# A change to a kernel

A Trainium2 kernel in Tile for eight cores. Each change is traced through the code before it is run; then its result is given, and at the end why.

## The inputs

From the reference program:

~~~python
D_MODEL = 4096
BATCH = 1
SEQ = 256
DEPTH = 1
HEAD_DIM = 128
N_SB_HEADS = 16
N_DIL_HEADS = 16
SB_WIDTH = N_SB_HEADS * HEAD_DIM
DIL_WIDTH = N_DIL_HEADS * HEAD_DIM
MIX_WIDTH = SB_WIDTH + DIL_WIDTH
SPLIT_SIZES = (SB_WIDTH, SB_WIDTH, SB_WIDTH, SB_WIDTH, DIL_WIDTH, DIL_WIDTH, DIL_WIDTH, DIL_WIDTH)
IN_COLS = sum(SPLIT_SIZES)
SPLIT_POINTS = tuple(sum(SPLIT_SIZES[:i + 1]) for i in range(len(SPLIT_SIZES) - 1))
Q_BLOCK = 128
DIL_PAIRS = ((128, 1), (512, 4), (2048, 16))
ALIBI_MAX_BIAS = 8.0
EPS = 1e-6
kernel_name = 'hybrid_stickbreak_dilated_block'
_drawn_inputs = setup_float32
def setup_float32(seed: int = 0) -> dict:
    key = jax.random.key(0)
    ks = jax.random.split(key, 10)
    x = jax.random.normal(ks[0], (BATCH, SEQ, D_MODEL), jnp.float32)
    c = jax.random.normal(ks[1], (BATCH, D_MODEL), jnp.float32)
    w_ada = jax.random.normal(ks[2], (DEPTH, D_MODEL, 3 * D_MODEL), jnp.float32) * D_MODEL ** -0.5
    b_ada = 0.01 * jax.random.normal(ks[3], (DEPTH, 3 * D_MODEL), jnp.float32)
    g_norm = 1.0 + 0.1 * jax.random.normal(ks[4], (DEPTH, D_MODEL), jnp.float32)
    w_in = jax.random.normal(ks[5], (DEPTH, D_MODEL, IN_COLS), jnp.float32) * D_MODEL ** -0.5
    g_sb = 1.0 + 0.1 * jax.random.normal(ks[6], (DEPTH, SB_WIDTH), jnp.float32)
    g_dil = 1.0 + 0.1 * jax.random.normal(ks[7], (DEPTH, DIL_WIDTH), jnp.float32)
    w_out = jax.random.normal(ks[8], (DEPTH, MIX_WIDTH, D_MODEL), jnp.float32) * MIX_WIDTH ** -0.5
    g_final = 1.0 + 0.1 * jax.random.normal(ks[9], (D_MODEL,), jnp.float32)
    return {'x': x, 'c': c, 'w_ada': w_ada, 'b_ada': b_ada, 'g_norm': g_norm,
            'w_in': w_in, 'g_sb': g_sb, 'g_dil': g_dil, 'w_out': w_out, 'g_final': g_final}
def setup_float32(seed=0):
    import zlib
    import numpy as np
    out = dict(_drawn_inputs(seed))
    spreads = {}
    factors = {'b_ada': 4.867}
    for name, (base, spread) in spreads.items():
        noise = np.random.default_rng([zlib.crc32(name.encode()), seed]).standard_normal(out[name].shape)
        drawn = base * np.exp(spread * noise) if base else spread * noise
        out[name] = jnp.asarray(drawn.astype(out[name].dtype))
    for name, factor in factors.items():
        out[name] = (out[name] * factor).astype(out[name].dtype)
    return out
def setup_inputs():
    return {k: jnp.asarray(v).astype(jnp.bfloat16) for k, v in setup_float32(0).items()}
~~~

## The kernel

This version passes the check below. Parts that the changes do not touch are left out, as marked.

~~~python
import math
import numpy as np
import concourse.bass as bass
from concourse import mybir
from concourse.libnrt import PhysicalAddress, get_dma_mask_from_physical, logical_to_physical_core_id
NCORES = 8
D = 4096
S = 256
KT = D // 128
EPS = 1e-6
F32 = mybir.dt.float32
BF16 = mybir.dt.bfloat16
AF = mybir.ActivationFunctionType
ALU = mybir.AluOpType
GROUP = [list(range(NCORES))]
AXES = ("core_a", "core_b", "hbm")
def input_shard_spec():
    return {
        "g_sb": (None, AXES),
        "g_dil": (None, AXES),
        "w_out": (None, None, AXES),
        "g_final": (AXES,),
    }
def _constants():
    import ml_dtypes
    i = np.arange(128)
    ntri = -(i[:, None] >= i[None, :]).astype(np.float64)
    return np.concatenate([np.eye(128), ntri], axis=1).astype(ml_dtypes.bfloat16)
def _key_counts():
    import ml_dtypes
    dist = np.arange(S)[:, None] - np.arange(S)[None, :]
    mult = ((dist >= 0) & (dist <= 128)).astype(int)
    for r in (4, 16):
        mult = mult + ((dist >= 0) & (dist % r == 0))
    return np.concatenate([mult[0:128, 0:128], mult[128:256]], axis=1).astype(ml_dtypes.bfloat16)
def _slopes():
    s = -(2.0 ** (-8.0 * np.arange(1, 17) / 16)).astype(np.float32)
    return np.ascontiguousarray(np.broadcast_to(s.reshape(NCORES, 1, 2), (NCORES, 128, 2)))
def kernel(tc, ins, outs):
    nc = tc.nc
# ... lines 41 to 43 left out
    w_out, g_final = ins["w_out"], ins["g_final"]
    const_d = nc.inline_tensor(_constants(), name="const_bf")
    count_d = nc.inline_tensor(_key_counts(), name="key_counts")
    slope_d = nc.inline_tensor(_slopes(), name="slopes")
    with (
        tc.sbuf_pool(name="const", bufs=1) as cp,
        tc.sbuf_pool(name="wts", bufs=21) as wp,
        tc.sbuf_pool(name="work", bufs=2) as wk,
        tc.psum_pool(name="pj", bufs=3) as pj,
        tc.psum_pool(name="pa", bufs=2) as pa,
        tc.psum_pool(name="pm", bufs=3) as pm,
    ):
        xr = cp.tile([128, 2, D], BF16, name="xr")
        def load_x(eng, rt, lo):
            eng.dma_start(out=xr[:, rt, lo:lo + 2048], in_=x[0, rt * 128:(rt + 1) * 128, lo:lo + 2048])
        crow = cp.tile([32, 128], BF16, name="crow")
        nc.sync.dma_start(out=crow[:], in_=c[0, :].rearrange("(a b) -> a b", b=128))
        cst = cp.tile([128, 640], BF16, name="cst")
        nc.sync.dma_start(out=cst[:, 0:256], in_=const_d[:, :])
        load_x(nc.scalar, 0, 0)
        load_x(nc.scalar, 0, 2048)
        nc.scalar.preload_act_table_set("natural_log_exp_and_others")
        load_x(nc.sync, 1, 0)
        load_x(nc.sync, 1, 2048)
        pid_s = nc.sync.partition_id()
        pid_g = nc.gpsimd.partition_id()
        ident, ntri = cst[:, 0:128], cst[:, 128:256]
        nones, mean, neg = cst[:, 256:384], cst[:, 384:512], cst[:, 512:640]
        nc.gpsimd.memset(nones, -1.0)
        nc.gpsimd.memset(mean, 1.0 / 128)
        vec = cp.tile([108, 128], BF16, name="vec")
        bias = cp.tile([128, 768], F32, name="bias")
        count = cp.tile([128, 384], BF16, name="count")
        slope = cp.tile([128, 2], F32, name="slope")
        dist = cp.tile([128, 384], F32, name="dist")
        base = cp.tile([128, 384], F32, name="base")
        nc.gpsimd.dma_start(out=vec[0:64, :], in_=b_ada[0, 0:8192].rearrange("(a b) -> a b", b=128))
        nc.gpsimd.dma_start(out=vec[64:96, :], in_=g_norm[0, :].rearrange("(a b) -> a b", b=128))
        nc.gpsimd.dma_start(out=vec[96:98, :], in_=g_sb[0, :].rearrange("(a b) -> a b", b=128))
        nc.gpsimd.dma_start(out=vec[98:100, :], in_=g_dil[0, :].rearrange("(a b) -> a b", b=128))
        nc.gpsimd.dma_start(out=vec[104:108, :], in_=g_final[:].rearrange("(a b) -> a b", b=128))
        nc.gpsimd.dma_start(
            out=vec[100:104, :],
            in_=b_ada[0, bass.ds(pid_g * 512 + 8192, 512)].rearrange("(a b) -> a b", b=128),
        )
        nc.gpsimd.dma_start(out=slope[:], in_=slope_d[bass.ds(pid_g, 1), :, :].rearrange("a p f -> (a p) f"))
        nc.gpsimd.iota(dist[:, 0:128], [[-1, 128]], base=0, channel_multiplier=1, allow_small_or_imprecise_dtypes=True)
        nc.gpsimd.iota(dist[:, 128:384], [[-1, 256]], base=128, channel_multiplier=1, allow_small_or_imprecise_dtypes=True)
        nc.gpsimd.tensor_scalar(out=neg, in0=ntri, scalar1=1e30, scalar2=None, op0=ALU.mult)
        def late_loads():
            d = nc.sync.dma_start(out=count[:], in_=count_d[:, :])
            tc.add_manual_dep(
                d.ins, stream[-2].ins.name,
                mybir.DependencyInfo(mybir.DependencyClass.Sync, mybir.DependencyReason.DATA),
                reason="bounded DMA queue",
            )
        xs = cp.tile([128, 2, 512], BF16, name="xs")
        ones32 = cp.tile([128, 1], F32, name="ones32")
        nc.vector.memset(ones32[:], 1.0)
        ones_col = cp.tile([128, 1], BF16, name="ones_col")
        nc.vector.memset(ones_col[:], 1.0)
        eps = cp.tile([128, 1], F32, name="eps")
        nc.vector.memset(eps[:], EPS)
        warm = cp.tile([128, 1], F32, name="warm")
        nc.scalar.activation(out=warm[:], in_=eps[:], func=AF.Ln)
        stream = []
        def wload(src, name, pieces=1):
            t = wp.tile([128, 8 * 256], BF16, name=name, tag="w")
            w = t[:].rearrange("p (k f) -> p k f", f=src.shape[-1])
            n = src.shape[1] // pieces
            for i in range(0, src.shape[1], n):
                d = nc.sync.dma_start(out=w[:, i:i + n, :], in_=src[:, i:i + n, :])
                depth = {1: 3, 2: 4, 4: 8}[pieces]
                if len(stream) >= depth:
                    tc.add_manual_dep(
                        d.ins, stream[-depth].ins.name,
                        mybir.DependencyInfo(mybir.DependencyClass.Sync, mybir.DependencyReason.DATA),
                        reason="bounded DMA queue",
                    )
                stream.append(d)
            return w
        mod_off = (pid_s >> 2) * (D - 1024) + pid_s * 256
        def load_mod(quarter, q4):
            return wload(
                w_ada[0, q4 * 1024:(q4 + 1) * 1024, bass.ds(mod_off + quarter * 1024, 256)].rearrange(
                    "(k p) f -> p k f", p=128
                ), f"ada{quarter}{q4}",
            )
        def load_gate(q8):
            return wload(
                w_ada[0, q8 * 512:(q8 + 1) * 512, bass.ds(pid_s * 512 + 2 * D, 512)].rearrange(
                    "(k p) f -> p k f", p=128
                ), f"gate{q8}", 2,
            )
        def load_in(group, q4, pieces=1):
            return wload(
                w_in[0, q4 * 1024:(q4 + 1) * 1024, bass.ds(pid_s * 256 + group * 2048, 256)].rearrange(
                    "(k p) f -> p k f", p=128
                ), f"win{group}{q4}", pieces,
            )
        def load_out(q8, pieces=2):
            return wload(
                w_out[0, q8 * 512:(q8 + 1) * 512, :].rearrange("(k p) f -> p k f", p=128), f"wout{q8}", pieces,
            )
        order = tc.manual_schedule(engines={mybir.EngineType.PE, mybir.EngineType.Activation, mybir.EngineType.DVE, mybir.EngineType.Pool})
        order.__enter__()
        cs = cp.tile([128, 32], BF16, name="cs")
        csf = cp.tile([128, 32], F32, name="csf")
        ident32 = cp.tile([128, 128], F32, name="ident32")
        order_in = (1, 0, 2, 3, 5, 4, 7, 6)
        win, wmod = {}, {}
        for q4 in range(4):
            wmod[0, q4] = load_mod(0, q4)
        sq = cp.tile([128, D], BF16, name="sq", tag="ys")
        sq2 = cp.tile([128, 1024], BF16, name="sq2", tag="yd")
        ss = cp.tile([128, 2, 6], F32, name="ss")
        rs = cp.tile([128, 2], F32, name="rs")
        diag = cp.tile([128, 2, 128], BF16, name="diag")
        hT = cp.tile([128, KT, S], BF16, name="hT", tag="hT")
        def squares_act(rt, i, lo, n):
            nc.scalar.activation(
                out=sq[:, 0:n], in_=xr[:, rt, lo:lo + n], func=AF.Square, accum_out=ss[:, rt, i:i + 1]
            )
        def squares_dve(rt, i, lo, n):
            return nc.vector.tensor_tensor_reduce(
                out=sq2[:, 0:n], in0=xr[:, rt, lo:lo + n], in1=xr[:, rt, lo:lo + n], scale=1.0, scalar=0.0,
                op0=ALU.mult, op1=ALU.add, accum_out=ss[:, rt, i:i + 1],
            )
        def rms(rt, n):
            r1 = rs[:, rt:rt + 1]
            nc.vector.tensor_reduce(out=r1, in_=ss[:, rt, 0:n], axis=mybir.AxisListType.X, op=ALU.add)
            nc.scalar.activation(out=r1, in_=r1, func=AF.Ln, scale=1.0 / D, bias=eps[:])
            nc.scalar.activation(out=r1, in_=r1, func=AF.Exp, scale=-0.5)
            nc.vector.tensor_scalar(out=diag[:, rt, :], in0=ident, scalar1=r1, scalar2=None, op0=ALU.mult)
        def transpose_x(rt, g):
            pool, tag = ((pa, "a"), (pj, "j"))[g % 2]
            tp = pool.tile([128, 4, 128], F32, name="tp", tag=tag)
            for j in range(4):
                kt = g * 4 + j
                nc.tensor.matmul(
                    tp[:, j, :], lhsT=xr[:, rt, kt * 128:(kt + 1) * 128], rhs=diag[:, rt, :],
                    start=(j == 0), stop=True, skip_group_check=True,
                )
            return tp
        def keep_x(rt, g, tp, on_act):
            dst = hT[:, g * 4:(g + 1) * 4, rt * 128:(rt + 1) * 128]
            if on_act:
                nc.scalar.copy(out=dst, in_=tp[:])
            else:
                nc.vector.tensor_copy(out=dst, in_=tp[:])
        def matvec(ps, nb, kt, w, first, last):
            n = w.shape[1]
            for k in range(n):
                for b in range(nb):
                    nc.tensor.matmul(
                        ps[:, b:b + 1], lhsT=w[:, k, b * 128:(b + 1) * 128], rhs=cs[:, kt + k:kt + k + 1],
                        start=(first and k == 0 and b == 0), stop=(last and k == n - 1), skip_group_check=True,
                    )
        mod_ps = {}
        sent = []
        def mod_chunks(quarter, chunks):
            if 0 in chunks:
                mod_ps[quarter] = pm.tile([128, 2], F32, name="modps", tag="m")
            for i in chunks:
                matvec(mod_ps[quarter], 2, i * 8, wmod[quarter, i], i == 0, i == 3)
        def mac(acc, w, kt, ks):
            for k in ks:
                s1 = csf[:, kt + k:kt + k + 1]
                if kt + k == mac_first[0]:
                    nc.vector.tensor_scalar(out=acc[:], in0=w[:, k, :], scalar1=s1, scalar2=None, op0=ALU.mult)
                else:
                    nc.vector.scalar_tensor_tensor(
                        out=acc[:], in0=w[:, k, :], scalar=s1, in1=acc[:], op0=ALU.mult, op1=ALU.add
                    )
        mac_first = [8]
        def mac_sum(ps, acc, nb):
            for b in range(nb):
                nc.tensor.matmul(
                    ps[:, b:b + 1], lhsT=acc[:, b * 128:(b + 1) * 128], rhs=ones32[:],
                    start=False, stop=True, skip_group_check=True,
                )
        def mod_send(quarter):
            mcol = cp.tile([128, 2], F32, name="mcol")
            sent.append(nc.vector.tensor_copy(out=mcol[:], in_=mod_ps[quarter][:]))
            mall = cp.tile([128, 8, 2], F32, name="mall")
            with tc.collective(replica_groups=GROUP, shared_outs=[mall[:]], sems=1) as cc:
                inc = cc.remote_dma_broadcast_einops(
                    mall[:], mcol[:], remote_sem=cc.sems[0], repeat="R p c -> S p R c"
                )
                cc.wait_inc(cc.sems[0], inc, acquire=[mall[:]])
            return mall
        def mod_cols(quarter, mall):
            m = mall[:].rearrange("p r c -> p (r c)")
            lo, hi = quarter * 8, quarter * 8 + 8
            sh = cp.tile([128, 8], F32, name="sh")
            sc = cp.tile([128, 8], F32, name="sc")
            nc.vector.tensor_tensor(out=sc[:], in0=m[:, 8:16], in1=cols[:, 64 + lo:64 + hi], op=ALU.mult)
            nc.vector.tensor_tensor(out=sh[:], in0=m[:, 0:8], in1=cols[:, lo:hi], op=ALU.add)
            nc.vector.tensor_tensor(out=sc[:], in0=sc[:], in1=g1[:, lo:hi], op=ALU.add)
            return sc, sh
        def mod_tile(dst, src, s1, s2, on_act):
            if on_act:
                nc.scalar.activation(out=dst, in_=src, func=AF.Identity, scale=s1, bias=s2)
            else:
                nc.vector.tensor_scalar(
                    out=dst, in0=src, scalar1=s1, scalar2=s2, op0=ALU.mult, op1=ALU.add
                )
        def mod_apply(quarter, mall):
            sc, sh = mod_cols(quarter, mall)
            for i in range(8):
                h = hT[:, quarter * 8 + i, :]
                mod_tile(h, h, sc[:, i:i + 1], sh[:, i:i + 1], i % 3 == 2)
        def proj(group, quarter, between=None, at=4):
            ps = pj.tile([128, 2, 256], F32, name="psj", tag="j")
            w = win[group, quarter]
            for k in range(8):
                if k == at and between is not None:
                    between()
                kt = quarter * 8 + k
                for t in range(2):
                    sl = slice(t * 128, (t + 1) * 128)
                    if group % 4 == 2:
                        nc.tensor.matmul(ps[:, t, :], lhsT=hT[:, kt, sl], rhs=w[:, k, :],
                                         start=(k == 0 and t == 0), stop=(k == 7), skip_group_check=True)
                    else:
                        nc.tensor.matmul(ps[:, t, :], lhsT=w[:, k, sl], rhs=hT[:, kt, :],
                                         start=(k == 0 and t == 0), stop=(k == 7), skip_group_check=True)
            return ps
        inv = 1.0 / math.sqrt(128.0)
        accs = cp.tile([128, 8, 2, 256], F32, name="accs")
        acc = {g: accs[:, g, :, :] for g in range(8)}
        def accumulate(group, quarter, out=None, between=None, at=4):
            ps = proj(group, quarter, between, at)
            scale = inv if group % 4 == 0 else 1.0
            if quarter == 0:
                nc.scalar.mul(out=acc[group], in_=ps[:], mul=scale)
            else:
                out = acc[group] if out is None else out
                nc.vector.scalar_tensor_tensor(
                    out=out, in0=ps[:], scalar=scale, in1=acc[group], op0=ALU.mult, op1=ALU.add
                )
        def kqv(group, name, between=None):
            t = wk.tile([128, 2, S], BF16, name=name)
            accumulate(group, 3, t[:], between)
            return t
        def silu_log(group):
            na = wk.tile([128, 2, S], F32, name="na")
            nc.scalar.activation(out=na[:], in_=acc[group], func=AF.Abs)
            nc.scalar.activation(out=na[:], in_=na[:], func=AF.Exp, scale=-1.0)
            nc.scalar.activation(out=na[:], in_=na[:], func=AF.Ln, bias=1.0)
            return na
        def silu_exp(group, na):
            nc.vector.scalar_tensor_tensor(
                out=na[:], in0=acc[group], scalar=0.0, in1=na[:], op0=ALU.min, op1=ALU.subtract
            )
            nc.scalar.activation(out=na[:], in_=na[:], func=AF.Exp)
        def silu_gain(group, gcol, na):
            z = acc[group]
            for h in range(2):
                nc.vector.scalar_tensor_tensor(
                    out=na[:, h, :], in0=z[:, h, :], scalar=gcol[:, h:h + 1], in1=na[:, h, :],
                    op0=ALU.mult, op1=ALU.mult,
                )
        def attend(probs, v):
            yps = pm.tile([128, 2, S], F32, name="yps", tag="m")
            for h in range(2):
                a = probs[h]
                nc.tensor.matmul(
                    yps[:, h, :], lhsT=v[:, 0, h * 128:(h + 1) * 128], rhs=a[:, 0:256],
                    start=(h == 0), stop=False, skip_group_check=True,
                )
                nc.tensor.matmul(
                    yps[:, h, 128:256], lhsT=v[:, 1, h * 128:(h + 1) * 128], rhs=a[:, 256:384],
                    start=False, stop=True, skip_group_check=True,
                )
            y2 = wk.tile([128, 2, S], BF16, name="y2")
            nc.scalar.activation(out=y2[:], in_=yps[:], func=AF.Square)
            return yps, y2
        def head_rstd(yps, y2, gain):
            msp = pm.tile([128, 2, S], F32, name="msp", tag="m")
            nc.tensor.matmul(
                msp[:].rearrange("p a b -> p (a b)"), lhsT=mean, rhs=y2[:].rearrange("p a b -> p (a b)"),
                start=True, stop=True,
            )
            nc.vector.tensor_tensor(out=gain[:], in0=yps[:], in1=gain[:], op=ALU.mult)
            rstd = wk.tile([128, 2, S], F32, name="rstd")
            nc.scalar.activation(out=rstd[:], in_=msp[:], func=AF.Ln, bias=eps[:])
            nc.scalar.activation(out=rstd[:], in_=rstd[:], func=AF.Exp, scale=-0.5)
            return rstd
        def exchange(gain, rstd, yT, every, eng):
            eng.tensor_tensor(out=yT[:], in0=gain[:], in1=rstd[:], op=ALU.mult)
            with tc.collective(replica_groups=GROUP, shared_outs=[every[:]], sems=1) as cc:
                inc = cc.remote_dma_broadcast_einops(
                    every[:], yT[:].rearrange("p h s -> p (h s)"), remote_sem=cc.sems[0],
                    repeat="R p f -> S p R f",
                )
                cc.wait_inc(cc.sems[0], inc, acquire=[every[:]])
        def mm(o, l, r, first=False):
            nc.tensor.matmul(o, lhsT=l, rhs=r, start=first, stop=True, skip_group_check=True)
        def sb_scores(kT, qT):
            zs, sps = [], []
            for h in range(2):
                z = pa.tile([128, 384], F32, name="z", tag="a")
# ... lines 347 to 351 left out
            es = [wk.tile([128, 384], F32, name="e") for _ in range(2)]
# ... lines 353 to 356 left out
            for h in range(2):
                nc.scalar.activation(out=es[h][:], in_=es[h][:], func=AF.Ln, bias=1.0)
                sp = wk.tile([128, 384], BF16, name="sp")
# ... lines 360 to 364 left out
        def sb_probs(zs, sps):
            probs = []
            for z, sp in zip(zs, sps):
                mm(z[:, 0:256], ntri, sp[:, 0:256])
                mm(z[:, 128:256], nones, sp[:, 256:384])
                mm(z[:, 256:384], ntri, sp[:, 256:384])
                a = wk.tile([128, 384], BF16, name="a")
                nc.scalar.activation(out=a[:], in_=z[:], func=AF.Exp)
                probs.append(a)
            return probs
        parts = ((0, 128), (128, 384))
        def dil_scores(kT, qT):
            zs = []
            for h in range(2):
                z = pa.tile([128, 384], F32, name="zd", tag="a")
                mm(z[:, 0:128], qT[:, h, 0:128], kT[:, h, 0:128], True)
                mm(z[:, 128:384], qT[:, h, 128:256], kT[:, h, :])
                zs.append(z)
            return zs
        def dil_exp(z, h):
            s = wk.tile([128, 384], F32, name="s")
            nc.vector.tensor_tensor(out=s[:], in0=z[:], in1=bias[:, h * 384:(h + 1) * 384], op=ALU.add)
            m = wk.tile([128, 2], F32, name="m")
            p = wk.tile([128, 384], BF16, name="p")
            den = wk.tile([128, 2], F32, name="den")
# ... lines 390 to 398 left out
        def dil_divide(p, den):
            nc.vector.reciprocal(out=den[:], in_=den[:])
            for t, (lo, hi) in enumerate(parts):
                nc.vector.tensor_scalar(
                    out=p[:, lo:hi], in0=p[:, lo:hi], scalar1=den[:, t:t + 1], scalar2=None, op0=ALU.mult
                )
        def dil_probs(ps):
            probs = []
            for p in ps:
                pT = pa.tile([128, 384], BF16, name="pT", tag="a")
                for b in range(3):
                    nc.tensor.transpose(
                        out=pT[:, b * 128:(b + 1) * 128], in_=p[:, b * 128:(b + 1) * 128], identity=ident
                    )
                a = wk.tile([128, 384], BF16, name="a")
                nc.vector.tensor_copy(out=a[:], in_=pT[:])
                probs.append(a)
            return probs
        cps = pm.tile([128, 32], BF16, name="cps", tag="m")
        nc.tensor.transpose(out=cps[:], in_=crow[:], identity=cst[0:32, 0:32])
        ce = cp.tile([128, 32], F32, name="ce")
        nc.scalar.activation(out=ce[:], in_=cps[:], func=AF.Exp, scale=-1.0)
        nc.vector.tensor_scalar(out=ce[:], in0=ce[:], scalar1=1.0, scalar2=None, op0=ALU.add)
        nc.vector.reciprocal(out=ce[:], in_=ce[:])
        nc.vector.tensor_tensor(out=cs[:], in0=cps[:], in1=ce[:], op=ALU.mult)
        nc.vector.tensor_copy(out=csf[:], in_=cs[:])
        nc.vector.tensor_copy(out=ident32[:], in_=ident)
        def squares(rt, i):
            squares_act(rt, 2 * i, i * 2048, 1088)
            squares_dve(rt, 2 * i + 1, i * 2048 + 1088, 960)
        def turn(rt, g):
            for i in range(g, g + 2):
                keep_x(rt, i, transpose_x(rt, i), i % 2 == 1)
        squares(0, 0)
        squares(0, 1)
        rms(0, 4)
        squares(1, 0)
        turn(0, 0)
        squares(1, 1)
        rms(1, 4)
        mod_chunks(0, range(0, 1))
        turn(0, 2)
        turn(0, 4)
        mod_chunks(0, range(1, 2))
        turn(1, 0)
        mod_chunks(0, range(2, 3))
        mod_chunks(0, range(3, 4))
        mall = mod_send(0)
        vps = pm.tile([128, 108], BF16, name="vps", tag="m")
        nc.tensor.transpose(out=vps[:], in_=vec[:], identity=cst[0:108, 0:108])
        cols = cp.tile([128, 108], F32, name="cols")
        nc.vector.tensor_copy(out=cols[:], in_=vps[:])
        g1 = cp.tile([128, 32], F32, name="g1")
        nc.vector.scalar_tensor_tensor(
            out=g1[:], in0=cols[:, 32:64], scalar=1.0, in1=cols[:, 64:96], op0=ALU.add, op1=ALU.mult
        )
        turn(0, 6)
        late = [transpose_x(1, g) for g in range(2, 6)]
        nc.gpsimd.tensor_copy(out=xs[:, 0, :], in_=xr[:, 0, bass.ds(pid_g * 512, 512)])
        nc.gpsimd.tensor_copy(out=xs[:, 1, :], in_=xr[:, 1, bass.ds(pid_g * 512, 512)])
        for q in range(4):
            for i, group in enumerate(order_in):
                win[group, q] = load_in(group, q, 2 if q == 0 and i == 1 else 1)
                if q == 0 and i == 1:
                    tc.add_manual_dep(
                        stream[-1].ins, sent[0].ins.name,
                        mybir.DependencyInfo(mybir.DependencyClass.Sync, mybir.DependencyReason.DATA),
                        reason="the first exchange goes ahead of the weights",
                    )
                if 1 <= i <= 4 and q < 3:
                    wmod[q + 1, i - 1] = load_mod(q + 1, i - 1)
            if q == 0:
# ... lines 471 to 473 left out
        wouts += [load_out(q8) for q8 in range(4, 7)]
        gates += [load_gate(q8) for q8 in range(6, 8)]
        wouts.append(load_out(7, 4))
        spin = pm.tile([128, 512], F32, name="spin", tag="m")
        for i in range(2):
            nc.tensor.matmul(
                spin[:], lhsT=ident, rhs=xr[:, 0, 0:512], start=True, stop=True, skip_group_check=True
            )
        mod_apply(0, mall)
        for i in range(4):
            keep_x(1, 2 + i, late[i], i % 2 == 1)
        malls = []
        gdiag = cp.tile([128, 4, 128], BF16, name="gdiag")
        xsT = cp.tile([128, 4, S], BF16, name="xsT")
        for q in range(3):
            mids = {5: (3, 4)}
            ends = {2: (0, 1), 3: (1, 2), 4: (2, 3)}
            for i, group in enumerate(order_in):
                def between(i=i):
                    if i in mids:
                        mod_chunks(q + 1, range(*mids[i]))
                        malls.append(mod_send(q + 1))
                    if i == 7:
                        mod_apply(q + 1, malls.pop())
                accumulate(group, q, between=between)
                if q == 0 and i == 1:
                    turn(1, 6)
                if q == 2 and i == 0:
                    nc.gpsimd.tensor_scalar(out=base[:], in0=count[:], scalar1=1.0, scalar2=None, op0=ALU.max)
                    nc.scalar.activation(out=base[:], in_=base[:], func=AF.Ln)
                    out_of = bias[:, 0:384]
                    nc.gpsimd.tensor_scalar(
                        out=out_of, in0=count[:], scalar1=0.0, scalar2=-1e30, op0=ALU.is_equal, op1=ALU.mult
                    )
                    nc.gpsimd.tensor_tensor(out=base[:], in0=base[:], in1=out_of, op=ALU.add)
                if q == 2 and i in (3, 4):
                    nc.vector.scalar_tensor_tensor(
                        out=bias[:, (i - 3) * 384:(i - 2) * 384], in0=dist[:], scalar=slope[:, i - 3:i - 2],
                        in1=base[:], op0=ALU.mult, op1=ALU.add,
                    )
                if q == 1 and i == 1:
                    xps = pa.tile([128, 4, S], BF16, name="xps", tag="a")
                    for b in range(4):
                        for t in range(2):
                            nc.tensor.transpose(
                                out=xps[:, b, t * 128:(t + 1) * 128], in_=xs[:, t, b * 128:(b + 1) * 128],
                                identity=ident,
                            )
                    nc.scalar.copy(out=xsT[:], in_=xps[:])
                    for b in range(4):
                        nc.vector.tensor_scalar(
                            out=gdiag[:, b, :], in0=ident, scalar1=cols[:, 104 + b:105 + b], scalar2=None,
                            op0=ALU.mult,
                        )
                if i in ends:
                    mod_chunks(q + 1, range(*ends[i]))
        yT_s = cp.tile([128, 2, S], BF16, name="yT_s")
        yT_d = cp.tile([128, 2, S], BF16, name="yT_d")
        ys = cp.tile([128, 8, 512], BF16, name="ys", tag="ys")
        yd = cp.tile([128, 8, 512], BF16, name="yd")
# ... lines 534 to 548 left out
        def overlap():
            zs = dil_scores(kTd, qTd)
            for h in range(2):
                soft.append(dil_exp(zs[h], h))
# ... lines 553 to 557 left out
        gps = pj.tile([128, 4], F32, name="gps", tag="j")
        def gate_chunks(chunks):
            for q8 in chunks:
                matvec(gps, 4, q8 * 4, gates[q8], q8 == 0, False)
# ... lines 562 to 564 left out
        ops = [pj.tile([128, 4, 128], F32, name=f"ops{t}", tag="j") for t in range(2)]
        def project_out(q8, ks=range(4), ts=range(2)):
            src = ys if q8 < 4 else yd
            for k in ks:
                R, h = (q8 % 4) * 2 + k // 2, k % 2
                for b in range(4):
                    for t in ts:
                        nc.tensor.matmul(
                            ops[t][:, b, :], lhsT=wouts[q8][:, k, b * 128:(b + 1) * 128],
                            rhs=src[:, R, h * S + t * 128:h * S + (t + 1) * 128],
                            start=(q8 == 0 and k == 0 and b == 0), stop=(q8 == 7 and k == 3),
                            skip_group_check=True,
                        )
        warm_ps = pm.tile([128, 512], F32, name="warm_ps", tag="m")
        for i in range(1):
            nc.tensor.matmul(warm_ps[:], lhsT=ident, rhs=xr[:, 0, 0:512], start=True, stop=True, skip_group_check=True)
        yps, y2 = attend(probs, v)
        silu_exp(7, gain)
        silu_gain(7, cols[:, 98:100], gain)
        project_out(0, range(0, 2))
        rstd = head_rstd(yps, y2, gain)
        project_out(0, range(2, 4))
        exchange(gain, rstd, yT_d, yd, nc.vector)
        gacc = cp.tile([128, 512], F32, name="gacc")
        for q8 in range(2, 5):
            mac(gacc, gates[q8], q8 * 4, range(4))
        ghi = cp.tile([128, 2, 512], BF16, name="ghi")
        nc.vector.tensor_copy(out=ghi[:, 0, :], in_=gacc[:])
        nc.vector.tensor_tensor(out=ghi[:, 1, :], in0=gacc[:], in1=ghi[:, 0, :], op=ALU.subtract)
        for q8 in range(1, 7):
            project_out(q8)
# ... lines 596 to 598 left out
        for i in range(2):
            for b in range(4):
                nc.tensor.matmul(
                    gps[:, b:b + 1], lhsT=ghi[:, i, b * 128:(b + 1) * 128], rhs=ones_col[:],
                    start=False, stop=True, skip_group_check=True,
                )
        project_out(7, ts=(0,))
        project_out(7, range(0, 2), ts=(1,))
        gate = cp.tile([128, 4], F32, name="gate")
        nc.vector.tensor_tensor(out=gate[:], in0=gps[:], in1=cols[:, 100:104], op=ALU.add)
        both = cp.tile([128, 2, 8, 257], F32, name="got", tag="hT")
        nc.gpsimd.memset(both[:], 1.0)
        gots = [both[:, t, :, :] for t in range(2)]
        pays = []
        for t in range(2):
            pay = cp.tile([128, 257], F32, name=f"pay{t}")
            x1 = wk.tile([128, 4, 128], BF16, name="x1")
            junk = wk.tile([128, 4, 128], BF16, name="junk")
            pss = pm.tile([128, 1], F32, name="pss", tag="m")
            tsl = slice(t * 128, (t + 1) * 128)
            xps = []
            for i in range(2):
                xp = pa.tile([128, 2, 128], F32, name="xp", tag="a")
# ... lines 622 to 650 left out
        with tc.collective(replica_groups=GROUP, shared_outs=[both[:]], sems=2) as cc:
            for arm in tc.SwitchCoreId([mybir.EngineType.Pool], n=128):
                rank = arm.logical % 8
                base = arm.logical - rank
                if rank == 0:
                    cc.wait_entry_barrier(synchronizes=[both[:]])
                    n = sum(
                        bin(get_dma_mask_from_physical(
# ... lines 659 to 661 left out
                    for t in range(2):
                        nc.gpsimd.tensor_copy(out=gots[t][:, 0, :], in_=pays[t][:])
                        cc.wait_inc(cc.sems[t], n, acquire=[gots[t]])
                else:
                    dst = PhysicalAddress.from_phys(logical_to_physical_core_id(base), node_id=arm.node_id_4)
# ... lines 667 to 673 left out
        with tc.manual_schedule():
            for t in range(2):
                got = gots[t]
                rf = cp.tile([128, 1], F32, name=f"rf{t}")
# ... lines 678 to 699 left out
~~~

## The check

Each version is built for the chip and then run in the instruction-level simulator with its race detector on. The run must end, and the outputs must be finite and agree with the reference within bounds. A version can fail by a data race, a semaphore race, a deadlock, NaN or inf, wrong values, a read of memory that it has not written, or a refusal by the build. The simulator fills memory that was never written with NaN and refuses most reads of bytes that still belong to an earlier tile. Tile gives a tile its slot at its first write; tiles of one tag take their slots in the order in which the code first writes them, while other ready work may be reordered; a deadlock over slots is found when the kernel is built. The race detector takes semaphore waits and drains, with what follows from them, as order. Queue order serves between TensorE's matmuls and transposes, except in the row-tile case below; on another engine it does not order a compute instruction's write after an earlier compute instruction's read, whatever the distance. It also counts as data races, when nothing orders them, two engines on one PSUM bank and 32-partition quadrant, reads included; two matmuls from different row tiles of one tiling mode into one bank and quadrant; and two Pool instructions in which different Q7 cores both read or both write the same 16 partitions, the cores being counted from each operand's start partition. A wait on an engine's compute instruction covers its earlier compute instructions. Most reads of SBUF or PSUM bytes last written under another tensor's name are refused, padding included.

## Change 1, to the kernel above

~~~diff
--- before.py
+++ after.py
@@ -16,6 +16,7 @@
 AXES = ("core_a", "core_b", "hbm")
 def input_shard_spec():
     return {
+        "x": (None, ("core_b", "hbm"), None),
         "g_sb": (None, AXES),
         "g_dil": (None, AXES),
         "w_out": (None, None, AXES),
@@ -25,7 +26,8 @@
     import ml_dtypes
     i = np.arange(128)
     ntri = -(i[:, None] >= i[None, :]).astype(np.float64)
-    return np.concatenate([np.eye(128), ntri], axis=1).astype(ml_dtypes.bfloat16)
+    pair = (i[:, None] % 64 == i[None, :] % 64).astype(np.float64)
+    return np.concatenate([np.eye(128), ntri, pair], axis=1).astype(ml_dtypes.bfloat16)
 def _key_counts():
     import ml_dtypes
     dist = np.arange(S)[:, None] - np.arange(S)[None, :]
@@ -53,22 +55,18 @@
         tc.psum_pool(name="pa", bufs=2) as pa,
         tc.psum_pool(name="pm", bufs=3) as pm,
     ):
-        xr = cp.tile([128, 2, D], BF16, name="xr")
-        def load_x(eng, rt, lo):
-            eng.dma_start(out=xr[:, rt, lo:lo + 2048], in_=x[0, rt * 128:(rt + 1) * 128, lo:lo + 2048])
+        xq = cp.tile([128, 2048], BF16, name="xq")
+        nc.scalar.dma_start(out=xq[0:64, :], in_=x[0, :, 0:2048])
+        nc.sync.dma_start(out=xq[64:128, :], in_=x[0, :, 2048:4096])
         crow = cp.tile([32, 128], BF16, name="crow")
         nc.sync.dma_start(out=crow[:], in_=c[0, :].rearrange("(a b) -> a b", b=128))
-        cst = cp.tile([128, 640], BF16, name="cst")
-        nc.sync.dma_start(out=cst[:, 0:256], in_=const_d[:, :])
-        load_x(nc.scalar, 0, 0)
-        load_x(nc.scalar, 0, 2048)
+        cst = cp.tile([128, 768], BF16, name="cst")
+        nc.scalar.dma_start(out=cst[:, 0:384], in_=const_d[:, :])
         nc.scalar.preload_act_table_set("natural_log_exp_and_others")
-        load_x(nc.sync, 1, 0)
-        load_x(nc.sync, 1, 2048)
         pid_s = nc.sync.partition_id()
         pid_g = nc.gpsimd.partition_id()
-        ident, ntri = cst[:, 0:128], cst[:, 128:256]
-        nones, mean, neg = cst[:, 256:384], cst[:, 384:512], cst[:, 512:640]
+        ident, ntri, pair = cst[:, 0:128], cst[:, 128:256], cst[:, 256:384]
+        nones, mean, neg = cst[:, 384:512], cst[:, 512:640], cst[:, 640:768]
         nc.gpsimd.memset(nones, -1.0)
         nc.gpsimd.memset(mean, 1.0 / 128)
         vec = cp.tile([108, 128], BF16, name="vec")
@@ -97,7 +95,6 @@
                 mybir.DependencyInfo(mybir.DependencyClass.Sync, mybir.DependencyReason.DATA),
                 reason="bounded DMA queue",
             )
-        xs = cp.tile([128, 2, 512], BF16, name="xs")
         ones32 = cp.tile([128, 1], F32, name="ones32")
         nc.vector.memset(ones32[:], 1.0)
         ones_col = cp.tile([128, 1], BF16, name="ones_col")
@@ -156,41 +153,83 @@
             wmod[0, q4] = load_mod(0, q4)
         sq = cp.tile([128, D], BF16, name="sq", tag="ys")
         sq2 = cp.tile([128, 1024], BF16, name="sq2", tag="yd")
-        ss = cp.tile([128, 2, 6], F32, name="ss")
-        rs = cp.tile([128, 2], F32, name="rs")
-        diag = cp.tile([128, 2, 128], BF16, name="diag")
+        ss = cp.tile([128, 2], F32, name="ss")
+        rs = cp.tile([128, 3], F32, name="rs")
+        r16 = cp.tile([128, 1], BF16, name="r16")
+        diag = cp.tile([128, 128], BF16, name="diag")
+        rdiag = cp.tile([64, 64], F32, name="rdiag")
+        pair32 = cp.tile([128, 128], F32, name="pair32")
+        ones64 = cp.tile([64, 128], F32, name="ones64")
+        nc.vector.memset(ones64[:], 1.0)
         hT = cp.tile([128, KT, S], BF16, name="hT", tag="hT")
-        def squares_act(rt, i, lo, n):
+        mine = cp.tile([128, 2176], BF16, name="mine")
+        every = cp.tile([128, 4, 2176], BF16, name="every")
+        def rms():
             nc.scalar.activation(
-                out=sq[:, 0:n], in_=xr[:, rt, lo:lo + n], func=AF.Square, accum_out=ss[:, rt, i:i + 1]
-            )
-        def squares_dve(rt, i, lo, n):
-            return nc.vector.tensor_tensor_reduce(
-                out=sq2[:, 0:n], in0=xr[:, rt, lo:lo + n], in1=xr[:, rt, lo:lo + n], scale=1.0, scalar=0.0,
-                op0=ALU.mult, op1=ALU.add, accum_out=ss[:, rt, i:i + 1],
-            )
-        def rms(rt, n):
-            r1 = rs[:, rt:rt + 1]
-            nc.vector.tensor_reduce(out=r1, in_=ss[:, rt, 0:n], axis=mybir.AxisListType.X, op=ALU.add)
-            nc.scalar.activation(out=r1, in_=r1, func=AF.Ln, scale=1.0 / D, bias=eps[:])
-            nc.scalar.activation(out=r1, in_=r1, func=AF.Exp, scale=-0.5)
-            nc.vector.tensor_scalar(out=diag[:, rt, :], in0=ident, scalar1=r1, scalar2=None, op0=ALU.mult)
-        def transpose_x(rt, g):
+                out=sq[:, 0:1088], in_=xq[:, 0:1088], func=AF.Square, accum_out=ss[:, 0:1]
+            )
+            nc.vector.tensor_tensor_reduce(
+                out=sq2[:, 0:960], in0=xq[:, 1088:2048], in1=xq[:, 1088:2048], scale=1.0, scalar=0.0,
+                op0=ALU.mult, op1=ALU.add, accum_out=ss[:, 1:2],
+            )
+            sums = pm.tile([128, 1], F32, name="sums", tag="m")
+            for i in range(2):
+                nc.tensor.matmul(sums[:], lhsT=pair32[:], rhs=ss[:, i:i + 1], start=(i == 0), stop=(i == 1))
+            r1 = rs[:, 0:1]
+            nc.scalar.activation(out=r1, in_=sums[:], func=AF.Ln, scale=1.0 / D, bias=eps[:])
+            nc.scalar.activation(out=r16[:], in_=r1, func=AF.Exp, scale=-0.5)
+            nc.vector.tensor_copy(out=rs[:, 1:2], in_=r16[:])
+            nc.vector.tensor_scalar(out=diag[:], in0=ident, scalar1=rs[:, 1:2], scalar2=None, op0=ALU.mult)
+        def turn(g):
             pool, tag = ((pa, "a"), (pj, "j"))[g % 2]
-            tp = pool.tile([128, 4, 128], F32, name="tp", tag=tag)
-            for j in range(4):
-                kt = g * 4 + j
+            tp = pool.tile([128, 512], F32, name="tp", tag=tag)
+            for i in range(4):
+                j = g * 4 + i
                 nc.tensor.matmul(
-                    tp[:, j, :], lhsT=xr[:, rt, kt * 128:(kt + 1) * 128], rhs=diag[:, rt, :],
-                    start=(j == 0), stop=True, skip_group_check=True,
-                )
-            return tp
-        def keep_x(rt, g, tp, on_act):
-            dst = hT[:, g * 4:(g + 1) * 4, rt * 128:(rt + 1) * 128]
-            if on_act:
+                    tp[:, i * 128:(i + 1) * 128], lhsT=xq[:, j * 128:(j + 1) * 128], rhs=diag[:],
+                    start=(i == 0), stop=True, skip_group_check=True,
+                )
+            dst = mine[:, g * 512:(g + 1) * 512]
+            if g % 2 == 1:
                 nc.scalar.copy(out=dst, in_=tp[:])
             else:
                 nc.vector.tensor_copy(out=dst, in_=tp[:])
+        def norms():
+            nc.vector.reciprocal(out=rs[:, 2:3], in_=rs[:, 1:2])
+            nc.vector.tensor_scalar(
+                out=rdiag[:], in0=ident[0:64, 0:64], scalar1=rs[0:64, 2:3], scalar2=None, op0=ALU.mult
+            )
+            rps = pm.tile([128, 64], F32, name="rps", tag="m")
+            nc.tensor.matmul(rps[:], lhsT=ones64[:], rhs=rdiag[:], start=True, stop=True)
+            nc.vector.tensor_copy(out=mine[:, 2048:2176].bitcast(F32), in_=rps[:])
+        def first_exchange():
+            mcol = cp.tile([128, 2], F32, name="mcol")
+            sent.append(nc.vector.tensor_copy(out=mcol[:], in_=mod_ps[0][:]))
+            mall = cp.tile([128, 8, 2], F32, name="mall")
+            with tc.collective(replica_groups=GROUP, shared_outs=[every[:], mall[:]], sems=2) as cc:
+                for arm in tc.SwitchCoreId([mybir.EngineType.Pool], n=128):
+                    rank = arm.logical % 8
+                    base = arm.logical - rank
+                    dsts, mask = [], 0xFFFF
+                    for r in range(rank - rank % 4, rank - rank % 4 + 4):
+                        if r != rank:
+                            phys = logical_to_physical_core_id(base + r)
+                            mask &= get_dma_mask_from_physical(arm.pa.phys, phys)
+                            to = PhysicalAddress.from_phys(phys, node_id=arm.node_id_4)
+                            dsts.append(bass.Dst(
+                                every[:, rank % 4, :], rid=to.rid, pnc=to.pnc, write_sem=cc.sems[0].sem
+                            ))
+                    assert mask == 0xFFFF
+                    cc.remote_dma_fused([bass.RemoteDMATransfer(dma_engine_mask=mask, src=bass.Src(mine[:]), dsts=dsts)])
+                    nc.gpsimd.tensor_copy(
+                        out=every[:, rank % 4, :].bitcast(F32), in_=mine[:].bitcast(F32)
+                    )
+                inc = cc.remote_dma_broadcast_einops(
+                    mall[:], mcol[:], remote_sem=cc.sems[1], repeat="R p c -> S p R c"
+                )
+                cc.wait_inc(cc.sems[0], 3 * 16, acquire=[every[:]])
+                cc.wait_inc(cc.sems[1], inc, acquire=[mall[:]])
+            return mall
         def matvec(ps, nb, kt, w, first, last):
             n = w.shape[1]
             for k in range(n):
@@ -251,8 +290,11 @@
         def mod_apply(quarter, mall):
             sc, sh = mod_cols(quarter, mall)
             for i in range(8):
-                h = hT[:, quarter * 8 + i, :]
-                mod_tile(h, h, sc[:, i:i + 1], sh[:, i:i + 1], i % 3 == 2)
+                lo = (quarter % 2 * 8 + i) * 128 + quarter // 2 * 64
+                mod_tile(
+                    hT[:, quarter * 8 + i, :].rearrange("p (r t) -> p r t", r=4), every[:, :, lo:lo + 64],
+                    sc[:, i:i + 1], sh[:, i:i + 1], i % 3 == 2,
+                )
         def proj(group, quarter, between=None, at=4):
             ps = pj.tile([128, 2, 256], F32, name="psj", tag="j")
             w = win[group, quarter]
@@ -423,27 +465,13 @@
         nc.vector.tensor_tensor(out=cs[:], in0=cps[:], in1=ce[:], op=ALU.mult)
         nc.vector.tensor_copy(out=csf[:], in_=cs[:])
         nc.vector.tensor_copy(out=ident32[:], in_=ident)
-        def squares(rt, i):
-            squares_act(rt, 2 * i, i * 2048, 1088)
-            squares_dve(rt, 2 * i + 1, i * 2048 + 1088, 960)
-        def turn(rt, g):
-            for i in range(g, g + 2):
-                keep_x(rt, i, transpose_x(rt, i), i % 2 == 1)
-        squares(0, 0)
-        squares(0, 1)
-        rms(0, 4)
-        squares(1, 0)
-        turn(0, 0)
-        squares(1, 1)
-        rms(1, 4)
-        mod_chunks(0, range(0, 1))
-        turn(0, 2)
-        turn(0, 4)
-        mod_chunks(0, range(1, 2))
-        turn(1, 0)
-        mod_chunks(0, range(2, 3))
-        mod_chunks(0, range(3, 4))
-        mall = mod_send(0)
+        nc.vector.tensor_copy(out=pair32[:], in_=pair)
+        rms()
+        for g in range(4):
+            turn(g)
+        norms()
+        mod_chunks(0, range(4))
+        mall = first_exchange()
         vps = pm.tile([128, 108], BF16, name="vps", tag="m")
         nc.tensor.transpose(out=vps[:], in_=vec[:], identity=cst[0:108, 0:108])
         cols = cp.tile([128, 108], F32, name="cols")
@@ -452,10 +480,6 @@
         nc.vector.scalar_tensor_tensor(
             out=g1[:], in0=cols[:, 32:64], scalar=1.0, in1=cols[:, 64:96], op0=ALU.add, op1=ALU.mult
         )
-        turn(0, 6)
-        late = [transpose_x(1, g) for g in range(2, 6)]
-        nc.gpsimd.tensor_copy(out=xs[:, 0, :], in_=xr[:, 0, bass.ds(pid_g * 512, 512)])
-        nc.gpsimd.tensor_copy(out=xs[:, 1, :], in_=xr[:, 1, bass.ds(pid_g * 512, 512)])
         for q in range(4):
             for i, group in enumerate(order_in):
                 win[group, q] = load_in(group, q, 2 if q == 0 and i == 1 else 1)
@@ -477,14 +501,18 @@
         spin = pm.tile([128, 512], F32, name="spin", tag="m")
         for i in range(2):
             nc.tensor.matmul(
-                spin[:], lhsT=ident, rhs=xr[:, 0, 0:512], start=True, stop=True, skip_group_check=True
+                spin[:], lhsT=ident, rhs=xq[:, 0:512], start=True, stop=True, skip_group_check=True
             )
         mod_apply(0, mall)
-        for i in range(4):
-            keep_x(1, 2 + i, late[i], i % 2 == 1)
         malls = []
         gdiag = cp.tile([128, 4, 128], BF16, name="gdiag")
-        xsT = cp.tile([128, 4, S], BF16, name="xsT")
+        xsT = cp.tile([128, 4, S], F32, name="xsT")
+        for b in range(4):
+            nc.gpsimd.tensor_tensor(
+                out=xsT[:, b, :].rearrange("p (r t) -> p r t", r=4),
+                in0=every[:, :, bass.ds((pid_g & 3) * 512 + (pid_g >> 2) * 64 + b * 128, 64)],
+                in1=every[:, :, 2048:2176].bitcast(F32), op=ALU.mult,
+            )
         for q in range(3):
             mids = {5: (3, 4)}
             ends = {2: (0, 1), 3: (1, 2), 4: (2, 3)}
@@ -496,8 +524,6 @@
                     if i == 7:
                         mod_apply(q + 1, malls.pop())
                 accumulate(group, q, between=between)
-                if q == 0 and i == 1:
-                    turn(1, 6)
                 if q == 2 and i == 0:
                     nc.gpsimd.tensor_scalar(out=base[:], in0=count[:], scalar1=1.0, scalar2=None, op0=ALU.max)
                     nc.scalar.activation(out=base[:], in_=base[:], func=AF.Ln)
@@ -512,14 +538,6 @@
                         in1=base[:], op0=ALU.mult, op1=ALU.add,
                     )
                 if q == 1 and i == 1:
-                    xps = pa.tile([128, 4, S], BF16, name="xps", tag="a")
-                    for b in range(4):
-                        for t in range(2):
-                            nc.tensor.transpose(
-                                out=xps[:, b, t * 128:(t + 1) * 128], in_=xs[:, t, b * 128:(b + 1) * 128],
-                                identity=ident,
-                            )
-                    nc.scalar.copy(out=xsT[:], in_=xps[:])
                     for b in range(4):
                         nc.vector.tensor_scalar(
                             out=gdiag[:, b, :], in0=ident, scalar1=cols[:, 104 + b:105 + b], scalar2=None,
@@ -577,7 +595,7 @@
                         )
         warm_ps = pm.tile([128, 512], F32, name="warm_ps", tag="m")
         for i in range(1):
-            nc.tensor.matmul(warm_ps[:], lhsT=ident, rhs=xr[:, 0, 0:512], start=True, stop=True, skip_group_check=True)
+            nc.tensor.matmul(warm_ps[:], lhsT=ident, rhs=xq[:, 0:512], start=True, stop=True, skip_group_check=True)
         yps, y2 = attend(probs, v)
         silu_exp(7, gain)
         silu_gain(7, cols[:, 98:100], gain)
~~~

### Trace

1. Hunks in diff order.
   - The shard spec splits `x` over `("core_b","hbm")`: 256/4 = 64 rows per core.
   - `_constants` gains `pair`, giving 384 columns.
   - `xr` gives way to `xq` [128,2048]; `cst` grows to 768 columns, and `nones`, `mean` and `neg` move.
   - `xs` goes.
   - `ss`, `rs` and `diag` are reshaped. New tiles: `r16`, `rdiag`, `pair32`, `ones64`, `mine`, `every`. PSUM tag "m" gains `sums` and `rps`.
   - `turn`, `norms` and `first_exchange` (two semaphores) replace the old transposes and `mod_send(0)`.
   - `mod_apply` reads `every`.
   - The startup sequence is shortened; `late`, `turn(1, 6)` and the `xs` copies go.
   - `spin` and `warm_ps` read `xq`.
   - `xsT` becomes F32, written by Pool; the `xps` transposes go.

2. Load. Rows 0–63 of `xq` take columns 0–2047 of 64 tokens, rows 64–127 take columns 2048–4095, by two DMAs. All 128 partitions are written before any read. `cst[:, 0:384]` comes by DMA. The two memsets write 384:512 and 512:640, and `neg` writes 640:768 from `ntri`. All 768 columns have a writer, with no overlap.

3. Is the norm right across the halves? `pair32[p,q]` is 1 where p%64 = q%64. The two `sums` matmuls, K=128 and fp32, add both `ss` columns of rows t and t+64 with `start` on the first only, so each row gets its token's full sum over 4096. `r16` is rounded, and `rs[:, 1:2]` holds that rounded value, so its reciprocal undoes the same factor. Closed by `nc.vector.tensor_copy(out=rs[:, 1:2], in_=r16[:])`.

4. `turn(g)`: for j = g*4+i the output is `tp[f, p] = xq[p, j*128+f]*r[p]`. First trip g=0 writes `mine` 0:512, middle trip g=2 writes 1024:1536, last g=3 writes 1536:2048. Four 128-column fp32 pieces fill one 2 KiB bank; `start` falls on the first only, and the pieces are disjoint. The Trainium skill's PSUM page says bits left clear make a later matmul overwrite, which suits this. `norms` puts 64 fp32 into 2048:2176, so all 2176 columns of `mine` are written.

5. Indexing in `mod_apply`. Quarter 0, i=0: lo=0, kt 0. Quarter 1, i=7: lo=15*128, kt 15. Quarter 2, i=0: lo=64, the upper half of j=0, kt 16. Quarter 3, i=7: lo=15*128+64, kt 31. Columns lo..lo+63 of four ranks give 256 tokens in order. For `xsT`, rank 5: (5&3)*512 + 64 + b*128 gives j=4+b in the upper half, kt=20+b = 5*4+b. Correct. Both Pool inputs are in SBUF, and multiplying by the stored 1/r restores x.

6. Exchange counts. Each core receives from three peers, each with the asserted 16-engine mask: 3*16 = 48, which is `cc.wait_inc(cc.sems[0], 3 * 16, ...)`. The broadcast of `mall` has its own semaphore. The local Pool copy fills slot `rank % 4`; peers fill the other three. `every` has its own name and no earlier reader or writer, so a peer's write strikes no older data. Whether the mask is full for each pair cannot be computed from the code; `assert mask == 0xFFFF` would stop the build otherwise, and no printed line shows it false.

7. PSUM slots. First writes in "m" run `cps`, `sums`, `rps`, `modps`, `vps`, `spin` over three slots; `cps`, `sums` and `rps` are each evacuated by instructions written earlier than their slot's next user. The `late` tiles no longer hold "a" and "j" slots. No cycle.

8. `xsT` as F32: its consumer lies in the partly left-out tail (622–650), so nothing is concluded there. `gdiag` stays bf16.

9. Does SBUF still fit? Growth first. Removed: `xr` 16384, `xs` 2048, `xsT` 2048, `diag` 512, `cst` 1280, `ss` 64, `rs` 32: 22368. Added: `xq` 4096, `every` 4*2176*2 = 17408, `mine` 4352, `xsT` 4096, `cst` 1536, `diag` 256, `rdiag` 256, `pair32` 512, `ones64` 512, `ss`, `rs`, `r16` 96: 33120. Net growth is 10752 bytes per partition, so the total matters.

10. Total after, padded to 32 bytes.
    - "const": `xq` 4096, `crow` 256, `cst` 1536, `vec` 256, `bias` 3072, `count` 768, `slope` 32, `dist` and `base` 3072: 13088.
    - `ones32`, `ones_col`, `eps`, `warm` 128; `cs`, `csf`, `ident32` 704: 13920.
    - Tags "ys" and "yd" 16384: 30304. Statistics, `diag`, `rdiag`, `pair32`, `ones64` 1632: 31936.
    - Tag "hT", sized by `both` at 2*8*257*4 = 16448: 48384. `mine` and `every` 21760: 70144.
    - `mcol`, `mall`, `sh`, `sc` 160; `accs` 16384: 86688. `ce`, `cols`, `g1` 704: 87392.
    - `gdiag` 1024, `xsT` 4096, two `yT` 2048: 94560. `gacc`, `ghi`, `gate` 4128: 98688. Two `pay` 2112, two `rf` 64: 100864.
    - "wts": 21*4096 = 86016, giving 186880.
    - "work", two buffers each: `na` 4096, `y2` 2048, `rstd` 4096, `e` 3072, `sp` 1536, `a` 1536, `s` 3072, `m` 64, `p` 1536, `den` 64, `x1` 2048, `junk` 2048: 25216, giving 212096.

11. Still missing are the `kqv` tiles: `wk.tile([128, 2, S], BF16, name=name)`, 2048 per name. The calls are left out, but `kTd`, `qTd` and `v` are used, so at least one name exists: 214144 or more. With three names it is 218240. The Trainium skill's SBUF page puts the usable space at about 208 KiB, that is 212992 bytes. The total is over by 1152 at the least and by 5248 with three names.

12. Is that limit consistent with the passing version? Taking 10752 off gives 207488 with three names, which fits with 5504 to spare, less than the growth. Does a shared tag close the gap? `every`, `mine` and `xq` each have their own tag in a `bufs=1` pool; only `sq`, `sq2` and `both` share. No pool count is lowered, `bufs=21` included. The gap stays open; what remains uncertain is how exactly the builder draws the 208 KiB line.

13. Weighing: the arithmetic, semaphore counts and PSUM order trace clean. The space total goes past the usable SBUF on every schedule and would be met at the build, before any run. The forecast is a refusal for lack of SBUF space. If the builder's limit is looser, the riskiest access is the peers' write into `every`, closed by the 48-count wait.

Verdict before the run: the build refuses it (chance of passing: 40 in 100).

### Result

The version was refused by the build.

~~~text
ValueError: Not enough space for pool "work" with 30.625 kb per partition, max_allocated=0 in MemoryType.SB. There was 25.34375 kb per partition left
Pool allocated at kernel.py:72
~~~

## Trying a fix

Steps 9 to 12 found this overflow. Pool "work" asks for 30.625 kb and 25.34375 kb is left: short by 5.28125 kb, 5408 bytes. `every` is idle before `yd` begins, so `yd` can take its slot; tag "yd" then holds only `sq2`.

~~~diff
--- before.py
+++ after.py
@@ -549,5 +549,5 @@
         yT_d = cp.tile([128, 2, S], BF16, name="yT_d")
         ys = cp.tile([128, 8, 512], BF16, name="ys", tag="ys")
-        yd = cp.tile([128, 8, 512], BF16, name="yd")
+        yd = cp.tile([128, 8, 512], BF16, name="yd", tag="every")
         kT = kqv(1, "kT")
         qT = kqv(0, "qT")
~~~

Tag "yd" shrinks from 8192 to 2048 bytes; tag "every" stays at 17408. The 6144 bytes freed exceed 5408 by 736. Peers' writes into `yd` must follow the local reads of `every` in `xsT` and `mod_apply(3)`, all written earlier; `both` already follows `hT` in one slot this way, so a deadlock is unlikely. The larger risk is a fault in the new exchange that the refusal hid. Chance of passing: 72 in 100.

The patched version passed the check.

The patched version passed, without a run on a chip: 6144 bytes freed cover the 5408 missing and leave 736, and the new exchange, which the refused build never ran, passes with it. The patch cures the fault and keeps the whole change. It gives up one freedom: peers' writes into `yd` now wait for this core's reads of `every`, the last of which in the code are in `mod_apply(3)`. Whether that wait is ever felt was not shown.

## Why change 1 failed

The rule is the message's: a pool must fit in the space left, and the skill's SBUF page gives about 208 KiB usable. "work" opens after `cp` and `wp`, so it meets an overflow that grew in `cp`. The kernel before the change had 10752 − 5408 = 5344 bytes to spare, which protected it.

On a chip. The build refuses this version, so no program exists and nothing reaches a chip.

The trace in hindsight. The forecast was right, and steps 9 to 11 decided it: growth 10752, and "work" at 25216 plus three `kqv` names of 2048 is 31360 bytes, the size the build gives.

Step 11 "5248 with three names": the shortfall is 5408. Step 12 "5504 to spare": 5344. The 160 bytes lie in left-out tiles or in the limit; no printed line says which. Step 12 "only `sq`, `sq2` and `both` share" is also untrue: `mcol` and `mall` are written in both `first_exchange` and `mod_send`, and step 10 counts them once.

The number of `kqv` names was a guess from left-out calls; the build's size agrees with three exactly, if the left-out lines hold no other "work" tile. Step 8 left `xsT`'s consumer open and step 6 the mask assert; the patched version leaves both as they were and passed.

To carry over. When a change swaps tiles in an SBUF pool for gathered or wider ones, add up the padded bytes of every pool against the roughly 208 KiB usable, taking the largest tile per tag times `bufs`, since the pool refused is the first that no longer fits, which need not be the one that grew.
